# A change to a kernel

A Trainium2 kernel in Tile. Each change is traced through the code before it is run; then its result is given, and at the end why.

## The inputs

From the reference program:

~~~python
D_MODEL = 1024
BATCH = 1
SEQ = 512
DEPTH = 1
DEC_BATCH = 8
DEC_SEQ = 4
PAST_LEN = 4096
PAGE_SIZE = 128
HG_HEADS = 4
HG_DK = 128
HG_DV = 128
HG_CHUNK = 64
MLA_HEADS = 4
QK_NOPE = 128
QK_ROPE = 64
V_DIM = 128
Q_LORA = 768
KV_LORA = 256
ROPE_THETA = 10000.0
Q_BLOCK = 128
D_FF = 2816
EPS = 1e-6
HG_KW = HG_HEADS * HG_DK
HG_WIDTH = HG_HEADS * HG_DV
MLA_WIDTH = MLA_HEADS * V_DIM
MIX_WIDTH = HG_WIDTH + MLA_WIDTH
IN_SIZES = (HG_KW, HG_KW, HG_WIDTH, HG_WIDTH, Q_LORA, KV_LORA, QK_ROPE)
IN_WIDTH = sum(IN_SIZES)
IN_OFFSETS = [int(v) for v in np.cumsum(IN_SIZES)[:-1]]
N_NORMS = 6
kernel_name = "hymba_hgrn2_mla_macaron_step"
_drawn_inputs = setup_inputs
def setup_inputs(seed: int = 0) -> dict:
    key = jax.random.key(seed)
    ks = jax.random.split(key, 20)
    n_pages = PAST_LEN // PAGE_SIZE
    n_used = DEC_BATCH * n_pages
    n_pool = (5 * n_used) // 4
    nrm = lambda k, shape, s: jax.random.normal(k, shape, dtype=jnp.float32) * s
    page_table = jax.random.permutation(ks[5], n_pool)[:n_used].reshape(DEC_BATCH, n_pages).astype(jnp.int32)
    return {
        "x_prompt": nrm(ks[0], (BATCH, SEQ, D_MODEL), 1.0),
        "x_sample": nrm(ks[1], (DEC_BATCH, DEC_SEQ, D_MODEL), 1.0),
        "cache_kv_latent": nrm(ks[2], (DEPTH, n_pool, PAGE_SIZE, KV_LORA), 1.0),
        "cache_k_rope": nrm(ks[3], (DEPTH, n_pool, PAGE_SIZE, QK_ROPE), 1.0),
        "state_hgrn": nrm(ks[4], (DEPTH, DEC_BATCH, HG_HEADS, HG_DK, HG_DV), 0.5),
        "page_table": page_table,
        "hgrn_lb_logits": nrm(ks[6], (DEPTH + 1, HG_KW), 0.5),
        "norm_g": 1.0 + nrm(ks[7], (DEPTH, N_NORMS, D_MODEL), 0.1),
        "w_ffn_gate": nrm(ks[8], (DEPTH, 2, D_MODEL, D_FF), D_MODEL ** -0.5),
        "w_ffn_up": nrm(ks[9], (DEPTH, 2, D_MODEL, D_FF), D_MODEL ** -0.5),
        "w_ffn_down": nrm(ks[10], (DEPTH, 2, D_FF, D_MODEL), D_FF ** -0.5),
        "w_in": nrm(ks[11], (DEPTH, D_MODEL, IN_WIDTH), D_MODEL ** -0.5),
        "q_norm_g": 1.0 + nrm(ks[12], (DEPTH, Q_LORA), 0.1),
        "w_q_up": nrm(ks[13], (DEPTH, Q_LORA, MLA_HEADS, QK_NOPE + QK_ROPE), Q_LORA ** -0.5),
        "kv_norm_g": 1.0 + nrm(ks[14], (DEPTH, KV_LORA), 0.1),
        "w_kv_up": nrm(ks[15], (DEPTH, KV_LORA, MLA_HEADS, QK_NOPE + V_DIM), KV_LORA ** -0.5),
        "hg_norm_g": 1.0 + nrm(ks[16], (DEPTH, HG_DV), 0.1),
        "w_out": nrm(ks[17], (DEPTH, MIX_WIDTH, D_MODEL), MIX_WIDTH ** -0.5),
    }
def setup_inputs(seed=0):
    import zlib
    import numpy as np
    out = dict(_drawn_inputs(seed))
    spreads = {}
    factors = {'cache_k_rope': 3.51, 'q_norm_g': 3.498}
    for name, (base, spread) in spreads.items():
        noise = np.random.default_rng([zlib.crc32(name.encode()), seed]).standard_normal(out[name].shape)
        drawn = base * np.exp(spread * noise) if base else spread * noise
        out[name] = __import__('jax').numpy.asarray(drawn.astype(out[name].dtype))
    for name, factor in factors.items():
        out[name] = (out[name] * factor).astype(out[name].dtype)
    return out
~~~

## The kernel

This version passes the check below. Parts that the changes do not touch are left out, as marked.

~~~python
import numpy as np
from contextlib import ExitStack, contextmanager
import concourse.bass as bass
import concourse.tile as tile
from concourse import mybir
from concourse._compat import with_exitstack
F32 = mybir.dt.float32
F32R = mybir.dt.float32r
BF16 = mybir.dt.bfloat16
I32 = mybir.dt.int32
U8 = mybir.dt.uint8
AF = mybir.ActivationFunctionType
ALU = mybir.AluOpType
AX = mybir.AxisListType
P = 128
D = 1024
KD = D // P
TP = 512
NB = 8
NT = 4
TS = NB * NT
T = TP + TS
HS = (256, T - 256)
HM = max(HS)
DFF = 2816
NF = DFF // P
FCH = (((0, 8), (8, 7), (15, 7)), ((0, 6), (6, 6), (12, 5), (17, 5)))
NH = 4
R = 256
RD = 64
QL = 768
KQ = QL // P
PAST = 4096
PAGE = 128
NPG = PAST // PAGE
ROWS = 8
NBLK = PAST * NB // (P * ROWS)
EPS = 1e-6
SCALE = 1.0 / float(np.sqrt(192.0))
NEG = -1e30
STAG = 3
PTB, PEB, QNB = 2, 2, 1
QB, DRATE = 1, 0.9
KHB, CHB, STB = 2, 2, 1
NAT_D, NAT_N = 8, 8
POOL_D, POOL_M, POOL_N = 4, 4, 4
LEVELS = (64, 32, 16, 8, 4, 2, 1)
C_ID, C_COS, C_SIN, C_RST, C_CAUS, C_NEW, C_VB, C_P8 = np.cumsum([0, 128, T, T, T, 128, TS, NB]).tolist()
C_W = C_P8 + 1
V_QG, V_KVG, V_HGG, V_LB = 48, 54, 56, 57
V_N = 65
def _constants():
# ... lines 53 to 55 left out
    pos = np.concatenate([np.arange(TP), PAST + np.tile(np.arange(NT), NB)]).astype(np.float32)
# ... lines 57 to 83 left out
):
    nc = tc.nc
    sb = ctx.enter_context(tc.tile_pool(name="sb", bufs=1))
    act = ctx.enter_context(tc.tile_pool(name="act", bufs=1))
    pp = ctx.enter_context(tc.tile_pool(name="pp", bufs=1, space=bass.MemoryType.PSUM))
    dr = ctx.enter_context(tc.tile_pool(name="dr", bufs=1, space=bass.MemoryType.DRAM))
    cur = [sb]
    def table(name):
        tc.keep_in_program_order(nc.scalar.preload_act_table_set(name))
    halves = (slice(0, HS[0]), slice(HS[0], T))
    BOTH = (0, 1)
    def mk(shape, dt, tag, bufs=1, pool=None):
        return (pool or cur[-1]).tile(shape, dt, name=tag, tag=tag, bufs=bufs)
    @contextmanager
    def scope(name):
        with tc.tile_pool(name=name, bufs=1) as p_:
            cur.append(p_)
            yield p_
            cur.pop()
    def ps(name, tag="ps"):
        return pp.tile([P, 512], F32, name=name, tag=tag, bufs=4)
    def f32(ap):
        return ap.bitcast(F32)
    def actslot(name, x, dt=F32, shape=None):
        return mk(shape or [P, KD, HS[x]], dt, name + "ab"[x], pool=act)
    ident = mk([P, P], F32, "ident")
    nc.scalar.dma_start(ident, cf[:, C_ID : C_ID + P])
    h = [actslot("h", x) for x in BOTH]
    def hslices(lo, n):
        out = []
        for x in BOTH:
            o = halves[x].start
            a, b = max(lo, o), min(lo + n, halves[x].stop)
            if a < b:
                out.append((x, slice(a - o, b - o), slice(a - lo, b - lo)))
        return out
# ... lines 120 to 131 left out
    ones = mk([P, P], F32, "ones")
# ... lines 133 to 139 left out
    lb = mk([P, NH], F32, "lb")
    lb1 = mk([P, NH], F32, "lb1")
# ... lines 142 to 146 left out
    with scope("cst"):
# ... lines 148 to 162 left out
        nc.vector.tensor_scalar(out=lb1, in0=lb, scalar1=-0.5, scalar2=0.5, op0=ALU.mult, op1=ALU.add)
        nc.vector.tensor_tensor(lb, lb, lb1, op=ALU.add)
# ... lines 165 to 179 left out
        nc.gpsimd.tensor_copy(msk, mskf)
    def gcol(j):
        return gv[:, j : j + 1]
    def split(hi, lo, src):
        nc.scalar.copy(hi, src)
        nc.vector.tensor_tensor(lo, src, f32(hi), op=ALU.subtract)
    def tmp(tag, n, bufs=2, pool=sb):
        return mk([P, HM], F32, tag, bufs, pool=pool)[:, :n]
    def sumsq(srcs):
        n = srcs[0].shape[-1]
        acc = tmp("ssq", n)
        for k, s in enumerate(srcs):
            if k == 0:
                nc.scalar.activation(acc, s, AF.Square)
            else:
                q = tmp("sq1", n)
                nc.scalar.activation(q, s, AF.Square)
                nc.vector.tensor_tensor(acc, acc, q, op=ALU.add)
        return allsum(acc)
    def allsum(acc):
        pr = ps("pr")
        n = acc.shape[-1]
        nc.tensor.matmul(pr[:, :n], ones, acc, start=True, stop=True)
        return pr[:, :n]
    def rstd(out, ss, n, r=None):
        t = tmp("rs_t", out.shape[-1])
        if r is None:
            nc.scalar.activation(t, ss, AF.Ln, scale=1.0 / n, bias=epst)
            nc.scalar.activation(out, t, AF.Exp, scale=-0.5)
        else:
            nc.vector.tensor_tensor(t, r, r, op=ALU.mult)
            nc.vector.scalar_tensor_tensor(t, ss, 1.0 / n, t, op0=ALU.mult, op1=ALU.mult)
            nc.scalar.activation(t, t, AF.Ln, scale=1.0, bias=epst)
            nc.scalar.activation(t, t, AF.Exp, scale=-0.5)
            nc.vector.tensor_tensor(out, t, r, op=ALU.mult)
    def scaled_split(hi, lo, src, g):
        nc.scalar.mul(hi, src, g)
        nc.vector.scalar_tensor_tensor(lo, src, g, f32(hi), op0=ALU.mult, op1=ALU.subtract)
    def make_u(norm, x):
        h_ = actslot("uh", x, F32R)
        l_ = actslot("ul", x, F32R)
        r = tmp("rn" + "ab"[x], HS[x], 1)
        for k in range(KD):
            scaled_split(h_[:, k], l_[:, k], h[x][:, k], gcol(norm * 8 + k))
        rstd(r, sumsq([h[x][:, k] for k in range(KD)]), D)
        return h_, l_, r
    wcnt = [0, 0]
    def weight(srcs, kt, bufs=0):
        w = mk([P, 8, P], F32, "wraw", 3, pool=sb)
        if bufs:
            wh = mk([P, 8, P], F32R, "whx", bufs)
            wl = mk([P, 8, P], F32R, "wlx", bufs)
        else:
            wh = mk([P, 8, P], F32R, "wh", 2, pool=sb)
            wl = mk([P, 8, P], F32R, "wl", 2, pool=sb)
        n = P // len(srcs)
        for i, s in enumerate(srcs):
            nc.sync.dma_start(w[:, :kt, i * n : (i + 1) * n], s)
        wcnt[0] += 1
        nc.scalar.copy(wh[:, :kt], w[:, :kt])
        eng = nc.gpsimd if wcnt[1] and wcnt[0] % POOL_D < wcnt[1] else nc.vector
        eng.tensor_tensor(wl[:, :kt], w[:, :kt], f32(wh[:, :kt]), op=ALU.subtract)
        return wh, wl, kt
    def mm3(out, pairs):
        n = 0
        last = 3 * len(pairs) - 1
        for (ah, al), (bh, bl) in pairs:
            for a, b in ((ah, bh), (ah, bl), (al, bh)):
                nc.tensor.matmul(out, a, b, start=n == 0, stop=n == last)
                n += 1
    def gemm(wt, act_):
        wh, wl, kt = wt
        acc = ps("acc", "acc")
        n = act_[0].shape[-1]
        mm3(acc[:, :n], [((wh[:, k], wl[:, k]), (act_[0][:, k], act_[1][:, k])) for k in range(kt)])
        return acc[:, :n]
    def wcols(w, k0, kt, c0, n=P):
        return w[k0 * P : (k0 + kt) * P, c0 : c0 + n].rearrange("(k p) f -> p k f", p=P)
    def scale_sq(acc, mT, d, g, norm):
        q = acc if d == 0 else tmp("sq1", acc.shape[-1])
        nc.scalar.activation(q, mT[:, d], AF.Square)
        if d:
            nc.vector.tensor_tensor(acc, acc, q, op=ALU.add)
        nc.scalar.mul(mT[:, d], mT[:, d], g[:, norm * 8 + d : norm * 8 + d + 1])
    def post(x, mT, acc, r):
        s = tmp("s_post", HS[x])
        rstd(s, allsum(acc), D, r)
        for k in range(0, KD, 2):
            ks = slice(k, k + 2)
            nc.vector.tensor_tensor(mT[:, ks], mT[:, ks], s[:, None, :].broadcast_to([P, 2, HS[x]]), op=ALU.mult)
            nc.vector.tensor_tensor(h[x][:, ks], h[x][:, ks], mT[:, ks], op=ALU.add)
    def ffn(i, n_pre, n_post, xs):
        u = {x: make_u(n_pre, x) for x in xs}
        r2 = {}
        for x in xs:
            r2[x] = tmp("rh" + "ab"[x], HS[x], 1, cur[-1])
            nc.vector.tensor_scalar_mul(r2[x], u[x][2], 0.5)
        mT = {x: actslot("m", x) for x in xs}
        for c, (f0, nf) in enumerate(FCH[i]):
            hh = {x: mk([P, FCH[i][0][1], HS[x]], F32R, "hh" + "ab"[x]) for x in xs}
            hl = {x: mk([P, FCH[i][0][1], HS[x]], F32R, "hl" + "ab"[x]) for x in xs}
            for j in range(nf):
                f = f0 + j
                wg_ = weight([wcols(w_g[i], 0, KD, f * P)], KD)
                ga = {x: gemm(wg_, u[x]) for x in xs}
                wu_ = weight([wcols(w_u[i], 0, KD, f * P)], KD)
                up = {x: gemm(wu_, u[x]) for x in xs}
                for x in xs:
                    s = tmp("sil", HS[x], 3, cur[-1])
                    t = tmp("sit", HS[x], 2, cur[-1])
                    nc.vector.tensor_tensor(s, ga[x], r2[x], op=ALU.mult)
                    nc.scalar.activation(t, s, AF.Tanh)
                    nc.vector.scalar_tensor_tensor(s, t, 1.0, s, op0=ALU.add, op1=ALU.mult)
                    nc.vector.tensor_tensor(s, s, up[x], op=ALU.mult)
                    split(hh[x][:, j], hl[x][:, j], s)
                yield
            last = c == len(FCH[i]) - 1
            if last:
                table("natural_log_exp_and_others")
                sacc = {x: tmp("ssm" + "ab"[x], HS[x], 1, cur[-1]) for x in xs}
            groups = [(d,) for d in range(KD)] if not last or len(xs) == 1 else [(d,) for d in range(KD - STAG)] + [tuple(range(KD - STAG, KD))]
            for grp in groups:
                wts = {d: weight([wcols(w_d[i], f0, nf, d * P)], nf, bufs=STAG if len(grp) > 1 else 0) for d in grp}
                for x in xs:
                    for d in grp:
                        acc = gemm(wts[d], (hh[x], hl[x]))
                        if c == 0:
                            nc.scalar.copy(mT[x][:, d], acc)
                        else:
                            nc.vector.tensor_tensor(mT[x][:, d], mT[x][:, d], acc, op=ALU.add)
                        if last:
                            scale_sq(sacc[x], mT[x], d, gq, n_post)
                yield
        for x in xs:
            post(x, mT[x], sacc[x], u[x][2])
    with scope("ffn0"):
        for _ in ffn(0, 0, 1, BOTH):
            pass
    wcnt[1] = POOL_M
    U = [make_u(2, x) for x in BOTH]
    hsp = [dr.tile([P, KD, HS[x]], F32, name="hsp%d" % x, tag="hsp%d" % x) for x in BOTH]
    for x in BOTH:
        nc.sync.dma_start(hsp[x], h[x])
    oT = [actslot("m", x) for x in BOTH]
    def unspill(x):
        h[x] = actslot("h", x)
        nc.sync.dma_start(h[x], hsp[x])
    dK = ctx.enter_context(tc.tile_pool(name="dk", bufs=1))
    qsT = mk([P, 3, NB, NT, NH], F32, "qsT", pool=dK)
    kss = mk([P, 3, TS], F32, "kss", pool=dK)
    cns = mk([TS, R], F32, "cns", pool=dK)
    q2 = qsT.rearrange("p j b t h -> p j (b t h)")
    def project(x):
        unspill(x)
        oh = actslot("uh", x, F32R)
        ol = actslot("ul", x, F32R)
        for k in range(KD):
            split(oh[:, k], ol[:, k], oT[x][:, k])
        mT = actslot("m", x)
        sacc = tmp("ssp", HS[x], 1, dK)
        for d in range(KD):
            acc = gemm(weight([wcols(w_o, 0, KD, d * P)], KD), (oh, ol))
            nc.scalar.copy(mT[:, d], acc)
            scale_sq(sacc, mT, d, gv, 3)
            yield
        post(x, mT, sacc, None)
    def store(x):
        for i in range(5):
            n = P if i < 4 else TS
            for x_, src, dst in hslices(i * P, n):
                if x_ != x:
                    continue
                m = src.stop - src.start
                yt = mk([P, D], F32, "yt", 2)
                for q in range(2):
                    py = ps("py")
                    for k in range(4):
                        nc.tensor.transpose(py[:m, k * P : (k + 1) * P], h[x][:, 4 * q + k, src], ident)
                    nc.scalar.copy(yt[:m, q * 512 : (q + 1) * 512], py[:m])
                nc.sync.dma_start(y_p[i * P + dst.start : i * P + dst.stop, :] if i < 4 else y_s, yt[:m])
    with scope("mix"):
        Kh = mk([P, 3, T], F32R, "ha", pool=act)
        Kl = mk([P, 3, T], F32R, "hb", pool=act)
# ... lines 363 to 365 left out
        Cnh = mk([P, 4, R], F32R, "Cnh")
        Cnl = mk([P, 4, R], F32R, "Cnl")
        qh = [mk([P, KQ, HS[x]], F32R, "qh%d" % x) for x in BOTH]
        ql = [mk([P, KQ, HS[x]], F32R, "ql%d" % x) for x in BOTH]
        s_q = [mk([P, HS[x]], F32, "s_q%d" % x) for x in BOTH]
        def zgemm(srcs):
            w = weight(srcs, KD)
            return [gemm(w, U[x]) for x in BOTH]
        def rope(dst, src):
            sw = mk([P, T], F32, "rp_sw")
            for a in range(4):
                b = a ^ 1
                nc.scalar.copy(sw[32 * a : 32 * a + 32], src[32 * b : 32 * b + 32])
            nc.vector.tensor_tensor(sw, sw, sinT, op=ALU.mult)
            nc.vector.tensor_tensor(dst, src, cosT, op=ALU.mult)
            nc.vector.tensor_tensor(dst, dst, sw, op=ALU.add)
        with scope("kv"):
            zc = mk([P, 2, T], F32, "zc")
            s_kv = mk([P, T], F32, "s_kv")
            for j in range(2):
                a = zgemm([wcols(w_in, 0, KD, 2816 + j * P)])
                for x, hs in enumerate(halves):
                    nc.scalar.copy(zc[:, j, hs], a[x])
            a = zgemm([wcols(w_in, 0, KD, 3072, RD)] * 2)
            krz = mk([P, T], F32, "krz")
            krT = mk([P, T], F32, "krT")
            for x, hs in enumerate(halves):
                nc.vector.tensor_tensor(krz[:, hs], a[x], U[x][2], op=ALU.mult)
            ssqa = [mk([P, HS[x]], F32, "ssqq%d" % x) for x in BOTH]
            def cq(j):
                a = zgemm([wcols(w_in, 0, KD, 2048 + j * P)])
                for x in BOTH:
                    scaled_split(qh[x][:, j], ql[x][:, j], a[x], gcol(V_QG + j))
                    q = tmp("sq1", HS[x])
                    nc.scalar.activation(ssqa[x] if j == 0 else q, a[x], AF.Square)
                    if j:
                        nc.vector.tensor_tensor(ssqa[x], ssqa[x], q, op=ALU.add)
            for j in range(3):
                cq(j)
            for x, hs in enumerate(halves):
                rstd(s_kv[:, hs], sumsq([zc[:, j, hs] for j in range(2)]), R, U[x][2])
            ckT = mk([P, 2, T], F32, "ckT")
            for j in range(2):
                nc.vector.scalar_tensor_tensor(ckT[:, j], zc[:, j], gcol(V_KVG + j), s_kv, op0=ALU.mult, op1=ALU.mult)
                split(Kh[:, j], Kl[:, j], ckT[:, j])
            rope(krT, krz)
            split(Kh[:, 2], Kl[:, 2], krT)
            for j in range(3, KQ):
                cq(j)
            for x in BOTH:
                rstd(s_q[x], allsum(ssqa[x]), QL, U[x][2])
            for i in range(5):
                n = P if i < 4 else TS
                po = ps("po")
                for j, (s, m) in enumerate(((ckT[:, 0], P), (ckT[:, 1], P), (krT[0:RD], RD))):
                    nc.tensor.transpose(po[:n, j * P : j * P + m], s[:, i * P : i * P + n], ident[:m, :m])
                cn = mk([P, R + RD], F32, "cn", 2)
                nc.scalar.copy(cn[:n], po[:n, : R + RD])
                if i < 4:
                    split(Cnh[:, i], Cnl[:, i], cn[:, :R])
                else:
                    nc.vector.tensor_copy(cns, cn[:n, :R])
                dst = (ckv_p[i * P : (i + 1) * P], kr_p[i * P : (i + 1) * P]) if i < 4 else (ckv_s, kr_s)
                nc.sync.dma_start(dst[0], cn[:n, :R])
                nc.sync.dma_start(dst[1], cn[:n, R:])
            for j in range(2):
                nc.vector.tensor_copy(kss[:, j], ckT[:, j, TP:])
            nc.vector.tensor_copy(kss[0:RD, 2], krT[0:RD, TP:])
        def hgrn(hd):
            def zcol(z, off):
                a = zgemm([wcols(w_in, 0, KD, off + hd * P)])
                for x, hs in enumerate(halves):
                    nc.vector.tensor_tensor(z[:, hs], a[x], U[x][2], op=ALU.mult)
# ... lines 439 to 441 left out
            nc.scalar.activation(sg, q, AF.Tanh, scale=0.5)
            nc.vector.scalar_tensor_tensor(q, sg, 1.0, q, op0=ALU.add, op1=ALU.mult)
# ... lines 444 to 447 left out
            nc.scalar.activation(f, k, AF.Tanh, scale=0.5)
            nc.vector.tensor_scalar(out=f, in0=f, scalar1=lb1[:, hd : hd + 1], scalar2=lb[:, hd : hd + 1], op0=ALU.mult, op1=ALU.add)
            nc.vector.tensor_scalar(out=k, in0=f, scalar1=-0.5, scalar2=0.5, op0=ALU.mult, op1=ALU.add)
# ... lines 451 to 466 left out
            nc.scalar.activation(sg, gt, AF.Tanh, scale=0.5)
            nc.vector.scalar_tensor_tensor(gt, sg, 1.0, gt, op0=ALU.add, op1=ALU.mult)
            A = mk([P, 4, P], F32, "g_A")
# ... lines 470 to 472 left out
            for l, m in enumerate(LEVELS + (0,)):
                if m:
                    n = (T if m <= 2 else TP) // (2 * m)
                    E = mk([P, T], F32, "g_E", 2)
                    X = mk([P, T], F32, "g_X", 2)
                    def v4(t):
                        return t[:, : n * 2 * m].rearrange("p (n t m) -> p n t m", t=2, m=m)
# ... lines 480 to 505 left out
            nc.vector.scalar_tensor_tensor(k, k, 2.0, kd, op0=ALU.mult, op1=ALU.mult)
# ... lines 507 to 515 left out
            nc.vector.tensor_scalar_mul(q, q, 0.5)
# ... lines 517 to 520 left out
            S = None
            for c in range(4):
# ... lines 523 to 533 left out
                S = S2
# ... lines 535 to 554 left out
        with scope("hg"):
# ... lines 556 to 559 left out
            hgc = mk([P, 1], F32, "hgc")
            nc.vector.tensor_scalar_mul(hgc, gcol(V_HGG), 0.5)
            for hd in range(NH):
                hgrn(hd)
        with scope("at2"):
# ... lines 565 to 568 left out
            wkv = actslot("uh", 1, F32, [P, 2, 1024])
            nc.sync.dma_start(wkv, w_kv.rearrange("(k p) f -> p k f", p=P))
            for g in range(2):
                pu = ps("pu")
                for i in range(2):
                    for j in range(2):
                        nc.tensor.transpose(pu[:, (2 * i + j) * P : (2 * i + j + 1) * P], wkv[:, j, (2 * g + i) * 256 : (2 * g + i) * 256 + P], ident)
                split(ukh[:, 2 * g : 2 * g + 2, :], ukl[:, 2 * g : 2 * g + 2, :], pu.rearrange("p (h r) -> p h r", h=2))
            wv = wkv.rearrange("p k (h c) -> p k h c", h=NH)[:, :, :, P:]
            for j in range(2):
                split(uvh[:, j], uvl[:, j], wv[:, j])
# ... lines 580 to 582 left out
            Q = [(qh[x], ql[x]) for x in BOTH]
            with scope("rp"):
# ... lines 585 to 595 left out
            att = ExitStack()
            att.enter_context(scope("at3"))
            qlt = {}
            def prep(hd, x):
                w = weight([wq[:, :, hd, :P]], KQ)
                a = gemm(w, Q[x])
                n = HS[x]
                qn = tmp("qn", n, 1, cur[-1])
                qnh = mk([P, HM], F32R, "qnh", QNB)[:, :n]
                qnl = mk([P, HM], F32R, "qnl", QNB)[:, :n]
                nc.vector.tensor_tensor(qn, a, s_q[x], op=ALU.mult)
                split(qnh, qnl, qn)
                if hd % 2 == 0:
                    qlt[x, hd // 2] = actslot(("ul", "uh")[hd // 2], 1, F32R, [P, 2, 2, 2, n])
                qlr = qlt[x, hd // 2][:, hd % 2]
                for j in range(2):
                    a = ps("acc", "acc")
                    js = slice(j * P, (j + 1) * P)
                    mm3(a[:, :n], [((ukh[:, hd, js], ukl[:, hd, js]), (qnh, qnl))])
                    split(qlr[:, 0, j], qlr[:, 1, j], a[:, :n])
                    if x == 1:
                        nc.scalar.copy(qsT[:, j, :, :, hd], a[:, n - TS : n].rearrange("p (b t) -> p b t", b=NB))
            def soft(hd, x):
# ... lines 619 to 623 left out
                for qt in (q0, q0 + 1):
                    qs = slice(qt * P, (qt + 1) * P)
                    ls = slice((qt - q0) * P, (qt - q0 + 1) * P)
                    N = (qt + 1) * P
# ... lines 628 to 640 left out
                for qt in (q0, q0 + 1):
                    N = (qt + 1) * P
# ... lines 643 to 679 left out
            def flush():
                for g in pend:
                    next(g, None)
                pend.clear()
            def attend(hd, x, mid=None):
                sv = soft(hd, x)
                if mid:
                    mid()
                flush()
                v = value(hd, x, sv)
                next(v)
                pend.append(v)
# ... lines 692 to 697 left out
            for hd in range(NH):
                attend(hd, 1, (lambda: prep(hd + 2, 1)) if hd < 2 else None)
                for _ in range(2):
                    next(pj, None)
            flush()
            for _ in pj:
                pass
            att.close()
    with scope("dec"):
# ... lines 707 to 713 left out
        def decode_prep():
            for j in range(10):
                for g in range(4):
                    src = q2[(j % 4) * 32 : (j % 4) * 32 + 32, j // 4]
                    if g % 2:
                        nc.scalar.copy(qrep[g * 32 : g * 32 + 32, j], src)
                    else:
                        nc.vector.tensor_copy(qrep[g * 32 : g * 32 + 32, j], src)
# ... lines 722 to 750 left out
        slots = ("uhb", "ulb", "hb")
        def decode():
            for b in range(NB):
# ... lines 754 to 758 left out
                for i in range(2):
# ... lines 760 to 814 left out
                    for c in range(16):
                        if c % 2 == 0:
                            ch = mk([P, 2, R], F32R, "ch", CHB)
                            cl = mk([P, 2, R], F32R, "cl", CHB)
# ... lines 819 to 856 left out
        wcnt[1] = POOL_N
        decode_prep()
        decode_new()
        ga, gb = decode(), ffn(1, 4, 5, (0,))
# ... lines 861 to 869 left out
        for _ in ga:
            pass
        decode_end()
        gp = project(1)
        while gp or gb:
            if gb and next(gb, gb) is gb:
                gb = None
            if gp and next(gp, gp) is gp:
                gp = None
    wcnt[1] = 0
    with scope("fin"):
        store(0)
        for _ in ffn(1, 4, 5, (1,)):
            pass
        store(1)
_OUTS = [
# ... lines 886 to 911 left out
def kernel(**inputs):
# ... lines 913 to 917 left out
    args = [nc.dram_tensor(n, a.shape, mybir.dt.from_np(a.dtype), kind="ExternalInput").ap() for n, a in arrays.items()]
    for i, (shape, _) in enumerate(_OUTS):
        args.append(nc.dram_tensor(f"out_{i}", shape, F32, kind="ExternalOutput").ap())
# ... lines 921 to 925 left out
~~~

## The check

Each version is built for the chip and then run in the instruction-level simulator with its race detector on. The run must end, and the outputs must be finite and agree with the reference within bounds. A version can fail by a data race, a semaphore race, a deadlock, NaN or inf, wrong values, a read of memory that it has not written, or a refusal by the build. The simulator fills memory that was never written with NaN and refuses most reads of bytes that still belong to an earlier tile. Tile gives a tile its slot at its first write; tiles of one tag take their slots in the order in which the code first writes them, while other ready work may be reordered; a deadlock over slots is found when the kernel is built.

## Change 1, to the kernel above

~~~diff
--- before.py
+++ after.py
@@ -38,12 +38,18 @@
 EPS = 1e-6
 SCALE = 1.0 / float(np.sqrt(192.0))
 NEG = -1e30
-STAG = 3
+STAG = 4
+PJ, PJU = ((0, 0, 0, 0), (2, 2, 2, 9)), 0
+NPS, PRT = {"ps": 4, "acc": 4, "pr": 1}, "ps"
+USQ, PPOOL = (), 2
+JOBS = (0, 1, 2, 6, 7, 8, 3, 4, 5)
+CQ, NST = (0, 0, 0, 0, 2), 3
+FILL = (3, (), 8)
 PTB, PEB, QNB = 2, 2, 1
-QB, DRATE = 1, 0.9
-KHB, CHB, STB = 2, 2, 1
+QB, DRATE = 1, 0.8
+KHB, STB = 2, 1
 NAT_D, NAT_N = 8, 8
-POOL_D, POOL_M, POOL_N = 4, 4, 4
+POOL_D, POOL_M, POOL_N, POOL_E, POOL_F = 4, 4, 4, 0, 4
 LEVELS = (64, 32, 16, 8, 4, 2, 1)
 C_ID, C_COS, C_SIN, C_RST, C_CAUS, C_NEW, C_VB, C_P8 = np.cumsum([0, 128, T, T, T, 128, TS, NB]).tolist()
 C_W = C_P8 + 1
@@ -88,20 +94,19 @@
     pp = ctx.enter_context(tc.tile_pool(name="pp", bufs=1, space=bass.MemoryType.PSUM))
     dr = ctx.enter_context(tc.tile_pool(name="dr", bufs=1, space=bass.MemoryType.DRAM))
     cur = [sb]
-    def table(name):
-        tc.keep_in_program_order(nc.scalar.preload_act_table_set(name))
+    nc.scalar.preload_act_table_set("natural_log_exp_and_others")
     halves = (slice(0, HS[0]), slice(HS[0], T))
     BOTH = (0, 1)
     def mk(shape, dt, tag, bufs=1, pool=None):
         return (pool or cur[-1]).tile(shape, dt, name=tag, tag=tag, bufs=bufs)
     @contextmanager
     def scope(name):
-        with tc.tile_pool(name=name, bufs=1) as p_:
+        with tc.tile_pool(name=name, bufs=1, reuse_waits="tile") as p_:
             cur.append(p_)
             yield p_
             cur.pop()
     def ps(name, tag="ps"):
-        return pp.tile([P, 512], F32, name=name, tag=tag, bufs=4)
+        return pp.tile([P, 512], F32, name=name, tag=tag, bufs=NPS[tag])
     def f32(ap):
         return ap.bitcast(F32)
     def actslot(name, x, dt=F32, shape=None):
@@ -160,8 +165,7 @@
         nc.vector.tensor_tensor(lbm, lbe[:, :NH], lbe[:, NH:], op=ALU.add)
         nc.vector.reciprocal(lbm, lbm)
         nc.vector.tensor_tensor(lb, lbe[:, :NH], lbm, op=ALU.mult)
-        nc.vector.tensor_scalar(out=lb1, in0=lb, scalar1=-0.5, scalar2=0.5, op0=ALU.mult, op1=ALU.add)
-        nc.vector.tensor_tensor(lb, lb, lb1, op=ALU.add)
+        nc.vector.tensor_scalar(out=lb1, in0=lb, scalar1=-1.0, scalar2=1.0, op0=ALU.mult, op1=ALU.add)
         pt_sb = mk([P, NBLK], I32, "pt_sb")
         nc.scalar.dma_start(pt_sb, ptl)
         p8 = mk([P, 1], F32, "p8")
@@ -185,7 +189,15 @@
         nc.vector.tensor_tensor(lo, src, f32(hi), op=ALU.subtract)
     def tmp(tag, n, bufs=2, pool=sb):
         return mk([P, HM], F32, tag, bufs, pool=pool)[:, :n]
-    def sumsq(srcs):
+    def sumsq_pe(srcs):
+        n = srcs[0].shape[-1]
+        pr = ps("pr", PRT)
+        for k, s in enumerate(srcs):
+            q = tmp("sq1", n)
+            nc.scalar.activation(q, s, AF.Square)
+            nc.tensor.matmul(pr[:, :n], ones, q, start=k == 0, stop=k == len(srcs) - 1)
+        return pr[:, :n]
+    def sumsq(srcs, eng=None):
         n = srcs[0].shape[-1]
         acc = tmp("ssq", n)
         for k, s in enumerate(srcs):
@@ -194,10 +206,10 @@
             else:
                 q = tmp("sq1", n)
                 nc.scalar.activation(q, s, AF.Square)
-                nc.vector.tensor_tensor(acc, acc, q, op=ALU.add)
+                (eng or nc.vector).tensor_tensor(acc, acc, q, op=ALU.add)
         return allsum(acc)
     def allsum(acc):
-        pr = ps("pr")
+        pr = ps("pr", PRT)
         n = acc.shape[-1]
         nc.tensor.matmul(pr[:, :n], ones, acc, start=True, stop=True)
         return pr[:, :n]
@@ -221,14 +233,14 @@
         r = tmp("rn" + "ab"[x], HS[x], 1)
         for k in range(KD):
             scaled_split(h_[:, k], l_[:, k], h[x][:, k], gcol(norm * 8 + k))
-        rstd(r, sumsq([h[x][:, k] for k in range(KD)]), D)
+        rstd(r, (sumsq_pe if norm in USQ else sumsq)([h[x][:, k] for k in range(KD)]), D)
         return h_, l_, r
     wcnt = [0, 0]
     def weight(srcs, kt, bufs=0):
         w = mk([P, 8, P], F32, "wraw", 3, pool=sb)
         if bufs:
-            wh = mk([P, 8, P], F32R, "whx", bufs)
-            wl = mk([P, 8, P], F32R, "wlx", bufs)
+            wh = mk([P, 8, P], F32R, "whx", STAG, pool=st)
+            wl = mk([P, 8, P], F32R, "wlx", STAG, pool=st)
         else:
             wh = mk([P, 8, P], F32R, "wh", 2, pool=sb)
             wl = mk([P, 8, P], F32R, "wl", 2, pool=sb)
@@ -264,20 +276,29 @@
     def post(x, mT, acc, r):
         s = tmp("s_post", HS[x])
         rstd(s, allsum(acc), D, r)
+        yield
         for k in range(0, KD, 2):
             ks = slice(k, k + 2)
-            nc.vector.tensor_tensor(mT[:, ks], mT[:, ks], s[:, None, :].broadcast_to([P, 2, HS[x]]), op=ALU.mult)
-            nc.vector.tensor_tensor(h[x][:, ks], h[x][:, ks], mT[:, ks], op=ALU.add)
-    def ffn(i, n_pre, n_post, xs):
-        u = {x: make_u(n_pre, x) for x in xs}
+            eng = nc.gpsimd if KD - k <= PPOOL else nc.vector
+            eng.tensor_tensor(mT[:, ks], mT[:, ks], s[:, None, :].broadcast_to([P, 2, HS[x]]), op=ALU.mult)
+            eng.tensor_tensor(h[x][:, ks], h[x][:, ks], mT[:, ks], op=ALU.add)
+    def sigmoid(out, z):
+        nc.scalar.activation(out, z, AF.Exp, scale=-1.0)
+        nc.scalar.activation(out, out, AF.Ln, bias=ones[:, :1])
+        nc.scalar.activation(out, out, AF.Exp, scale=-1.0)
+    def ffn(i, n_pre, n_post, xs, after=None, pre=None):
+        pool = cur[-1]
+        yield
+        u = pre or {x: make_u(n_pre, x) for x in xs}
         r2 = {}
         for x in xs:
-            r2[x] = tmp("rh" + "ab"[x], HS[x], 1, cur[-1])
-            nc.vector.tensor_scalar_mul(r2[x], u[x][2], 0.5)
+            r2[x] = u[x][2]
+        yield
         mT = {x: actslot("m", x) for x in xs}
+        ends = []
         for c, (f0, nf) in enumerate(FCH[i]):
-            hh = {x: mk([P, FCH[i][0][1], HS[x]], F32R, "hh" + "ab"[x]) for x in xs}
-            hl = {x: mk([P, FCH[i][0][1], HS[x]], F32R, "hl" + "ab"[x]) for x in xs}
+            hh = {x: mk([P, FCH[i][0][1], HS[x]], F32R, "hh" + "ab"[x], pool=pool) for x in xs}
+            hl = {x: mk([P, FCH[i][0][1], HS[x]], F32R, "hl" + "ab"[x], pool=pool) for x in xs}
             for j in range(nf):
                 f = f0 + j
                 wg_ = weight([wcols(w_g[i], 0, KD, f * P)], KD)
@@ -285,21 +306,20 @@
                 wu_ = weight([wcols(w_u[i], 0, KD, f * P)], KD)
                 up = {x: gemm(wu_, u[x]) for x in xs}
                 for x in xs:
-                    s = tmp("sil", HS[x], 3, cur[-1])
-                    t = tmp("sit", HS[x], 2, cur[-1])
+                    s = tmp("sil", HS[x], 3, pool)
+                    t = tmp("sit", HS[x], 2, pool)
                     nc.vector.tensor_tensor(s, ga[x], r2[x], op=ALU.mult)
-                    nc.scalar.activation(t, s, AF.Tanh)
-                    nc.vector.scalar_tensor_tensor(s, t, 1.0, s, op0=ALU.add, op1=ALU.mult)
+                    sigmoid(t, s)
+                    nc.vector.tensor_tensor(s, s, t, op=ALU.mult)
                     nc.vector.tensor_tensor(s, s, up[x], op=ALU.mult)
                     split(hh[x][:, j], hl[x][:, j], s)
                 yield
             last = c == len(FCH[i]) - 1
             if last:
-                table("natural_log_exp_and_others")
-                sacc = {x: tmp("ssm" + "ab"[x], HS[x], 1, cur[-1]) for x in xs}
+                sacc = {x: tmp("ssm" + "ab"[x], HS[x], 1, pool) for x in xs}
             groups = [(d,) for d in range(KD)] if not last or len(xs) == 1 else [(d,) for d in range(KD - STAG)] + [tuple(range(KD - STAG, KD))]
             for grp in groups:
-                wts = {d: weight([wcols(w_d[i], f0, nf, d * P)], nf, bufs=STAG if len(grp) > 1 else 0) for d in grp}
+                wts = {d: weight([wcols(w_d[i], f0, nf, d * P)], nf, bufs=len(grp) > 1) for d in grp}
                 for x in xs:
                     for d in grp:
                         acc = gemm(wts[d], (hh[x], hl[x]))
@@ -309,20 +329,28 @@
                             nc.vector.tensor_tensor(mT[x][:, d], mT[x][:, d], acc, op=ALU.add)
                         if last:
                             scale_sq(sacc[x], mT[x], d, gq, n_post)
+                    if last and grp is groups[-1]:
+                        ends.append((x, post(x, mT[x], sacc[x], u[x][2])))
+                        next(ends[-1][1])
                 yield
-        for x in xs:
-            post(x, mT[x], sacc[x], u[x][2])
+        for x, p in ends:
+            next(p, None)
+            if after:
+                after(x)
+    stg = ExitStack()
+    st = stg.enter_context(tc.tile_pool(name="st", bufs=1, side="right", reuse_waits="tile"))
     with scope("ffn0"):
-        for _ in ffn(0, 0, 1, BOTH):
+        U = [None, None]
+        hsp = [dr.tile([P, KD, HS[x]], F32, name="hsp%d" % x, tag="hsp%d" % x) for x in BOTH]
+        def pre_mix(x):
+            nc.sync.dma_start(hsp[x], h[x])
+            U[x] = make_u(2, x)
+        for _ in ffn(0, 0, 1, BOTH, pre_mix):
             pass
     wcnt[1] = POOL_M
-    U = [make_u(2, x) for x in BOTH]
-    hsp = [dr.tile([P, KD, HS[x]], F32, name="hsp%d" % x, tag="hsp%d" % x) for x in BOTH]
-    for x in BOTH:
-        nc.sync.dma_start(hsp[x], h[x])
     oT = [actslot("m", x) for x in BOTH]
     def unspill(x):
-        h[x] = actslot("h", x)
+        h[x] = mk([P, KD, HS[x]], F32, ("q0", "hb")[x], pool=act)
         nc.sync.dma_start(h[x], hsp[x])
     dK = ctx.enter_context(tc.tile_pool(name="dk", bufs=1))
     qsT = mk([P, 3, NB, NT, NH], F32, "qsT", pool=dK)
@@ -335,6 +363,7 @@
         ol = actslot("ul", x, F32R)
         for k in range(KD):
             split(oh[:, k], ol[:, k], oT[x][:, k])
+        yield
         mT = actslot("m", x)
         sacc = tmp("ssp", HS[x], 1, dK)
         for d in range(KD):
@@ -342,7 +371,7 @@
             nc.scalar.copy(mT[:, d], acc)
             scale_sq(sacc, mT, d, gv, 3)
             yield
-        post(x, mT, sacc, None)
+        yield from post(x, mT, sacc, None)
     def store(x):
         for i in range(5):
             n = P if i < 4 else TS
@@ -359,18 +388,46 @@
                 nc.sync.dma_start(y_p[i * P + dst.start : i * P + dst.stop, :] if i < 4 else y_s, yt[:m])
     with scope("mix"):
         Kh = mk([P, 3, T], F32R, "ha", pool=act)
-        Kl = mk([P, 3, T], F32R, "hb", pool=act)
+        zkv = mk([P, 3, T], F32, "hb", pool=act)
+        zc, krz = zkv[:, :2], zkv[:, 2]
         trig = mk([P, 2, T], F32, "trig")
         nc.scalar.dma_start(trig, cf[:, C_COS : C_COS + 2 * T].rearrange("p (i t) -> p i t", i=2))
         cosT, sinT = trig[:, 0], trig[:, 1]
         Cnh = mk([P, 4, R], F32R, "Cnh")
         Cnl = mk([P, 4, R], F32R, "Cnl")
-        qh = [mk([P, KQ, HS[x]], F32R, "qh%d" % x) for x in BOTH]
-        ql = [mk([P, KQ, HS[x]], F32R, "ql%d" % x) for x in BOTH]
+        q0 = mk([P, 2, KQ, HS[0]], F32R, "q0", pool=act)
+        q1 = mk([P, 2, KQ, HS[1]], F32R, "q1")
+        qh, ql = (q0[:, 0], q1[:, 0]), (q0[:, 1], q1[:, 1])
         s_q = [mk([P, HS[x]], F32, "s_q%d" % x) for x in BOTH]
         def zgemm(srcs):
             w = weight(srcs, KD)
             return [gemm(w, U[x]) for x in BOTH]
+        def cq(j, a, x):
+            scaled_split(qh[x][:, j], ql[x][:, j], a, gcol(V_QG + j))
+            q = tmp("sq1", HS[x])
+            nc.scalar.activation(s_q[x] if j == 0 else q, a, AF.Square)
+            if j:
+                nc.vector.tensor_tensor(s_q[x], s_q[x], q, op=ALU.add)
+        def kvz(j, a, x):
+            nc.scalar.copy(zkv[:, j, halves[x]], a)
+        def job(i):
+            if i < KQ:
+                return [wcols(w_in, 0, KD, 2048 + i * P)], cq, i
+            i -= KQ
+            if i < 2:
+                return [wcols(w_in, 0, KD, 2816 + i * P)], kvz, i
+            return [wcols(w_in, 0, KD, 3072, RD)] * 2, kvz, i
+        jobs = iter(JOBS)
+        def more(n):
+            for i in [i for _, i in zip(range(n), jobs)]:
+                srcs, ev, j = job(i)
+                for x, a in enumerate(zgemm(srcs)):
+                    ev(j, a, x)
+        first = [(weight(srcs, KD, True), ev, j) for srcs, ev, j in (job(next(jobs)) for _ in range(NST))]
+        for x in BOTH:
+            for w, ev, j in first:
+                ev(j, gemm(w, U[x]), x)
+        stg.close()
         def rope(dst, src):
             sw = mk([P, T], F32, "rp_sw")
             for a in range(4):
@@ -379,58 +436,6 @@
             nc.vector.tensor_tensor(sw, sw, sinT, op=ALU.mult)
             nc.vector.tensor_tensor(dst, src, cosT, op=ALU.mult)
             nc.vector.tensor_tensor(dst, dst, sw, op=ALU.add)
-        with scope("kv"):
-            zc = mk([P, 2, T], F32, "zc")
-            s_kv = mk([P, T], F32, "s_kv")
-            for j in range(2):
-                a = zgemm([wcols(w_in, 0, KD, 2816 + j * P)])
-                for x, hs in enumerate(halves):
-                    nc.scalar.copy(zc[:, j, hs], a[x])
-            a = zgemm([wcols(w_in, 0, KD, 3072, RD)] * 2)
-            krz = mk([P, T], F32, "krz")
-            krT = mk([P, T], F32, "krT")
-            for x, hs in enumerate(halves):
-                nc.vector.tensor_tensor(krz[:, hs], a[x], U[x][2], op=ALU.mult)
-            ssqa = [mk([P, HS[x]], F32, "ssqq%d" % x) for x in BOTH]
-            def cq(j):
-                a = zgemm([wcols(w_in, 0, KD, 2048 + j * P)])
-                for x in BOTH:
-                    scaled_split(qh[x][:, j], ql[x][:, j], a[x], gcol(V_QG + j))
-                    q = tmp("sq1", HS[x])
-                    nc.scalar.activation(ssqa[x] if j == 0 else q, a[x], AF.Square)
-                    if j:
-                        nc.vector.tensor_tensor(ssqa[x], ssqa[x], q, op=ALU.add)
-            for j in range(3):
-                cq(j)
-            for x, hs in enumerate(halves):
-                rstd(s_kv[:, hs], sumsq([zc[:, j, hs] for j in range(2)]), R, U[x][2])
-            ckT = mk([P, 2, T], F32, "ckT")
-            for j in range(2):
-                nc.vector.scalar_tensor_tensor(ckT[:, j], zc[:, j], gcol(V_KVG + j), s_kv, op0=ALU.mult, op1=ALU.mult)
-                split(Kh[:, j], Kl[:, j], ckT[:, j])
-            rope(krT, krz)
-            split(Kh[:, 2], Kl[:, 2], krT)
-            for j in range(3, KQ):
-                cq(j)
-            for x in BOTH:
-                rstd(s_q[x], allsum(ssqa[x]), QL, U[x][2])
-            for i in range(5):
-                n = P if i < 4 else TS
-                po = ps("po")
-                for j, (s, m) in enumerate(((ckT[:, 0], P), (ckT[:, 1], P), (krT[0:RD], RD))):
-                    nc.tensor.transpose(po[:n, j * P : j * P + m], s[:, i * P : i * P + n], ident[:m, :m])
-                cn = mk([P, R + RD], F32, "cn", 2)
-                nc.scalar.copy(cn[:n], po[:n, : R + RD])
-                if i < 4:
-                    split(Cnh[:, i], Cnl[:, i], cn[:, :R])
-                else:
-                    nc.vector.tensor_copy(cns, cn[:n, :R])
-                dst = (ckv_p[i * P : (i + 1) * P], kr_p[i * P : (i + 1) * P]) if i < 4 else (ckv_s, kr_s)
-                nc.sync.dma_start(dst[0], cn[:n, :R])
-                nc.sync.dma_start(dst[1], cn[:n, R:])
-            for j in range(2):
-                nc.vector.tensor_copy(kss[:, j], ckT[:, j, TP:])
-            nc.vector.tensor_copy(kss[0:RD, 2], krT[0:RD, TP:])
         def hgrn(hd):
             def zcol(z, off):
                 a = zgemm([wcols(w_in, 0, KD, off + hd * P)])
@@ -439,15 +444,15 @@
             q = mk([P, T], F32, "g_q", 2)
             sg = mk([P, T], F32, "g_sg")
             zcol(q, 0)
-            nc.scalar.activation(sg, q, AF.Tanh, scale=0.5)
-            nc.vector.scalar_tensor_tensor(q, sg, 1.0, q, op0=ALU.add, op1=ALU.mult)
+            sigmoid(sg, q)
+            nc.vector.tensor_tensor(q, q, sg, op=ALU.mult)
             f = mk([P, T], F32, "g_f", 2)
             k = mk([P, T], F32, "g_k", 2)
             b = mk([P, T], F32, "g_b")
             zcol(k, 512)
-            nc.scalar.activation(f, k, AF.Tanh, scale=0.5)
+            sigmoid(f, k)
             nc.vector.tensor_scalar(out=f, in0=f, scalar1=lb1[:, hd : hd + 1], scalar2=lb[:, hd : hd + 1], op0=ALU.mult, op1=ALU.add)
-            nc.vector.tensor_scalar(out=k, in0=f, scalar1=-0.5, scalar2=0.5, op0=ALU.mult, op1=ALU.add)
+            nc.vector.tensor_scalar(out=k, in0=f, scalar1=-1.0, scalar2=1.0, op0=ALU.mult, op1=ALU.add)
             nc.scalar.activation(f, f, AF.Ln)
             nc.vector.tensor_tensor_scan(b, rst, f, 0.0, op0=ALU.mult, op1=ALU.add)
             v = mk([P, T], F32, "g_f", 2)
@@ -464,8 +469,8 @@
             gt = mk([P, T], F32, "g_g")
             zcol(gt, 1536)
             sg = mk([P, T], F32, "g_sg")
-            nc.scalar.activation(sg, gt, AF.Tanh, scale=0.5)
-            nc.vector.scalar_tensor_tensor(gt, sg, 1.0, gt, op0=ALU.add, op1=ALU.mult)
+            sigmoid(sg, gt)
+            nc.vector.tensor_tensor(gt, gt, sg, op=ALU.mult)
             A = mk([P, 4, P], F32, "g_A")
             As = mk([TS, TS], F32, "g_As")
             nc.gpsimd.memset(A, 0.0)
@@ -503,7 +508,7 @@
                 bv = b[:, lo : lo + n * m].rearrange("p (n m) -> p n m", m=m)
                 nc.vector.tensor_tensor(kd[:, lo : lo + n * m].rearrange("p (n m) -> p n m", m=m), bv[:, :, m - 1 : m].broadcast_to([P, n, m]), bv, op=ALU.subtract)
             nc.scalar.activation(kd, kd, AF.Exp)
-            nc.vector.scalar_tensor_tensor(k, k, 2.0, kd, op0=ALU.mult, op1=ALU.mult)
+            nc.vector.tensor_tensor(k, k, kd, op=ALU.mult)
             kn = mk([P, 4, P], F32, "g_kn")
             tp = ps("tp")
             for c in range(4):
@@ -513,7 +518,6 @@
             nc.tensor.transpose(tp[:TS, :P], k[:, TP:], ident)
             ks = mk([TS, P], F32, "g_ks")
             nc.scalar.copy(ks, tp[:TS, :P])
-            nc.vector.tensor_scalar_mul(q, q, 0.5)
             S0 = mk([P, NB, P], F32, "g_S0")
             nc.sync.dma_start(S0, state[:, hd].rearrange("b k v -> k b v"))
             ob = mk([P, T], F32, "g_o")
@@ -557,31 +561,48 @@
             nc.scalar.dma_start(rst, cf[:, C_RST : C_RST + T])
             vblk = mk([TS, NB], F32, "vblk")
             nc.scalar.dma_start(vblk, cf[:TS, C_VB : C_VB + NB])
-            hgc = mk([P, 1], F32, "hgc")
-            nc.vector.tensor_scalar_mul(hgc, gcol(V_HGG), 0.5)
+            hgc = gcol(V_HGG)
             for hd in range(NH):
                 hgrn(hd)
+                more(CQ[hd])
         with scope("at2"):
             uvr = mk([P, 2, 2, NH, P], F32R, "uvr")
             uvh, uvl = uvr[:, 0], uvr[:, 1]
             ukr = mk([P, 2, NH, R], F32R, "ukr")
             ukh, ukl = ukr[:, 0], ukr[:, 1]
-            wkv = actslot("uh", 1, F32, [P, 2, 1024])
-            nc.sync.dma_start(wkv, w_kv.rearrange("(k p) f -> p k f", p=P))
-            for g in range(2):
-                pu = ps("pu")
-                for i in range(2):
-                    for j in range(2):
-                        nc.tensor.transpose(pu[:, (2 * i + j) * P : (2 * i + j + 1) * P], wkv[:, j, (2 * g + i) * 256 : (2 * g + i) * 256 + P], ident)
-                split(ukh[:, 2 * g : 2 * g + 2, :], ukl[:, 2 * g : 2 * g + 2, :], pu.rearrange("p (h r) -> p h r", h=2))
-            wv = wkv.rearrange("p k (h c) -> p k h c", h=NH)[:, :, :, P:]
-            for j in range(2):
-                split(uvh[:, j], uvl[:, j], wv[:, j])
             qrh = mk([P, 2, T], F32R, "qrh")
             qrl = mk([P, 2, T], F32R, "qrl")
             wq = w_q.rearrange("(k p) (h c) -> p k h c", p=P, c=192)
             Q = [(qh[x], ql[x]) for x in BOTH]
-            with scope("rp"):
+            with scope("kv"):
+                wkv = mk([P, 2, 1024], F32, "wkv")
+                nc.sync.dma_start(wkv, w_kv.rearrange("(k p) f -> p k f", p=P))
+                more(CQ[4])
+                s_kv = mk([P, T], F32, "s_kv")
+                krT = mk([P, T], F32, "krT")
+                for x, hs in enumerate(halves):
+                    nc.vector.tensor_tensor(krz[:, hs], krz[:, hs], U[x][2], op=ALU.mult)
+                for x, hs in enumerate(halves):
+                    rstd(s_kv[:, hs], sumsq([zc[:, j, hs] for j in range(2)]), R, U[x][2])
+                rope(krT, krz)
+                ckT = mk([P, 2, T], F32, "ckT")
+                for j in range(2):
+                    nc.vector.scalar_tensor_tensor(ckT[:, j], zc[:, j], gcol(V_KVG + j), s_kv, op0=ALU.mult, op1=ALU.mult)
+                Kl = mk([P, 3, T], F32R, "hb", pool=act)
+                for j in range(3):
+                    split(Kh[:, j], Kl[:, j], ckT[:, j] if j < 2 else krT)
+                for g in range(2):
+                    pu = ps("pu")
+                    for i in range(2):
+                        for j in range(2):
+                            nc.tensor.transpose(pu[:, (2 * i + j) * P : (2 * i + j + 1) * P], wkv[:, j, (2 * g + i) * 256 : (2 * g + i) * 256 + P], ident)
+                    split(ukh[:, 2 * g : 2 * g + 2, :], ukl[:, 2 * g : 2 * g + 2, :], pu.rearrange("p (h r) -> p h r", h=2))
+                wv = wkv.rearrange("p k (h c) -> p k h c", h=NH)[:, :, :, P:]
+                for j in range(2):
+                    split(uvh[:, j], uvl[:, j], wv[:, j])
+                more(9)
+                for x in BOTH:
+                    rstd(s_q[x], allsum(s_q[x]), QL, U[x][2])
                 for g in range(2):
                     w = weight([wq[:, :, 2 * g + i, P:] for i in range(2)], KQ)
                     a = [gemm(w, Q[x]) for x in BOTH]
@@ -593,6 +614,24 @@
                     split(qrh[:, g], qrl[:, g], qr)
                     for i in range(2):
                         nc.scalar.copy(qsT[0:RD, 2, :, :, 2 * g + i], qr[i * RD : (i + 1) * RD, TP:].rearrange("p (b t) -> p b t", b=NB))
+                cna = mk([P, 5, R + RD], F32, "uha", pool=act)
+                for i in range(5):
+                    n = P if i < 4 else TS
+                    po = ps("po")
+                    for j, (s, m) in enumerate(((ckT[:, 0], P), (ckT[:, 1], P), (krT[0:RD], RD))):
+                        nc.tensor.transpose(po[:n, j * P : j * P + m], s[:, i * P : i * P + n], ident[:m, :m])
+                    cn = cna[:, i]
+                    nc.scalar.copy(cn[:n], po[:n, : R + RD])
+                    if i < 4:
+                        split(Cnh[:, i], Cnl[:, i], cn[:, :R])
+                    else:
+                        nc.vector.tensor_copy(cns, cn[:n, :R])
+                    dst = (ckv_p[i * P : (i + 1) * P], kr_p[i * P : (i + 1) * P]) if i < 4 else (ckv_s, kr_s)
+                    nc.sync.dma_start(dst[0], cn[:n, :R])
+                    nc.sync.dma_start(dst[1], cn[:n, R:])
+                for j in range(2):
+                    nc.vector.tensor_copy(kss[:, j], ckT[:, j, TP:])
+                nc.vector.tensor_copy(kss[0:RD, 2], krT[0:RD, TP:])
             att = ExitStack()
             att.enter_context(scope("at3"))
             qlt = {}
@@ -695,14 +734,29 @@
                 attend(hd, 0, (lambda: prep(hd - 2, 1)) if hd >= 2 else None)
             flush()
             pj = project(0)
+            next(pj)
+            def mid(hd):
+                if hd < 2:
+                    prep(hd + 2, 1)
+                for _ in range(PJ[0][hd]):
+                    next(pj, None)
             for hd in range(NH):
-                attend(hd, 1, (lambda: prep(hd + 2, 1)) if hd < 2 else None)
-                for _ in range(2):
+                attend(hd, 1, lambda: mid(hd))
+                for _ in range(PJ[1][hd]):
                     next(pj, None)
+            if PJU:
+                u4 = make_u(4, 0)
             flush()
-            for _ in pj:
-                pass
+            if not PJU:
+                u4 = make_u(4, 0)
             att.close()
+    def start(g):
+        next(g)
+        return g
+    ffa = ExitStack()
+    ffa.enter_context(scope("ffa"))
+    gb = ffn(1, 4, 5, (0,), pre={0: u4})
+    next(gb)
     with scope("dec"):
         o3 = mk([P, 3, 2, P], F32, "o3")
         L3 = mk([P, 3, P], F32, "L3")
@@ -711,6 +765,8 @@
         for q in qbd:
             nc.gpsimd.memset(f32(q), 0.0)
         qrep = mk([P, 10, P], F32, "qrep")
+        cbs = mk([P, 2, 2, 2, R], F32R, "cbs"), mk([P, 2, 2, 2, R], F32R, "hb", pool=act)
+        cbuf = [cbs[i % 2][:, i // 2] for i in range(4)]
         def decode_prep():
             for j in range(10):
                 for g in range(4):
@@ -748,7 +804,7 @@
             for j in range(2):
                 nc.tensor.matmul(o[:, j * P : (j + 1) * P], cns[:, j * P : (j + 1) * P], pnT, start=True, stop=True)
             nc.vector.tensor_copy(o3[:, 2], o.rearrange("p (j q) -> p j q", j=4)[:, :2])
-        slots = ("uhb", "ulb", "hb")
+        slots = ("uhb", "ulb", "ha")
         def decode():
             for b in range(NB):
                 q = qbd[b % QB]
@@ -814,8 +870,7 @@
                     o = ps("o")
                     for c in range(16):
                         if c % 2 == 0:
-                            ch = mk([P, 2, R], F32R, "ch", CHB)
-                            cl = mk([P, 2, R], F32R, "cl", CHB)
+                            ch, cl = (cbuf[(c // 2) % 4][:, i] for i in range(2))
                             split(ch, cl, craws[c // 8][:, c % 8 : c % 8 + 2])
                         last = c == 15
                         nc.tensor.matmul(o[:32, :R], pq[:, c], ch[:, c % 2], start=c == 0, stop=False, skip_group_check=True)
@@ -857,7 +912,7 @@
         wcnt[1] = POOL_N
         decode_prep()
         decode_new()
-        ga, gb = decode(), ffn(1, 4, 5, (0,))
+        ga = decode()
         na, nb = 4 * 16, int((22 + 32) * DRATE)
         ia = ib = 0
         while ia < na:
@@ -870,18 +925,32 @@
         for _ in ga:
             pass
         decode_end()
+    wcnt[1] = POOL_E
+    def tail_a():
+        yield from gb
+        store(0)
+    with scope("fin"):
+        gB = ffn(1, 4, 5, (1,))
+        next(gB)
+        ta = tail_a()
+        def fill(n):
+            for _ in range(n):
+                next(ta, None)
         gp = project(1)
-        while gp or gb:
-            if gb and next(gb, gb) is gb:
-                gb = None
-            if gp and next(gp, gp) is gp:
-                gp = None
-    wcnt[1] = 0
-    with scope("fin"):
-        store(0)
-        for _ in ffn(1, 4, 5, (1,)):
+        next(gp)
+        fill(FILL[0])
+        for d, _ in enumerate(gp):
+            fill(d in FILL[1])
+        next(gB)
+        wcnt[1] = POOL_F
+        fill(FILL[2])
+        wcnt[1] = POOL_E
+        for _ in ta:
+            pass
+        for _ in gB:
             pass
         store(1)
+    ffa.close()
 _OUTS = [
     ((TP, D), (1, TP, D)), ((TS, D), (NB, NT, D)),
     ((TP, R), (1, 1, TP, R)), ((TP, RD), (1, 1, TP, RD)), ((NH, P, P), (1, 1, NH, P, P)),
~~~

### Trace

1. Hunks, in order.
- Constants: STAG 4, PJ, NPS, PRT, USQ, PPOOL, JOBS, CQ, NST, FILL and DRATE; CHB is removed.
- `table` becomes one preload; scopes gain `reuse_waits="tile"`; `ps` takes its count from NPS.
- `lb1` becomes 1-lb, and `lb` stays plain.
- `sumsq_pe` is added, and `allsum` uses tag PRT.
- `weight` stages `whx`/`wlx` in pool `st`.
- `post` becomes a generator with a GpSimd share; `sigmoid` uses Exp/Ln/Exp; `ffn` gains leading yields, `pre` and `after`.
- `st` is opened on the right side; `pre_mix` spills `h[x]` and forms `U[x]`.
- `unspill` uses tags `q0` and `hb`; `project` gains yields.
- Mix: `zkv` takes tag `hb`, `q0` goes in `act`, and a job list with `more(n)` replaces direct calls.
- The old `kv` scope is removed. HGRN loses its factors of 2.
- at2 holds the new `kv` scope, with `Kl` on tag `hb` and `cna` on `uha`.
- Projection and FFN are interleaved; `cbs` replaces `ch`/`cl`; decode slots become uhb, ulb, ha; the tail is rearranged.

2. PSUM. `NPS` gives "ps" 4 and "acc" 4. PRT is "ps", so tag "pr" is never created. Each tile is 512 fp32, one 2 KiB bank, and 4 + 4 = 8 banks. USQ is empty, so `sumsq_pe` is never called. This closes.

3. Staging. The last group in ffn0 is d = 4..7, four weights, with four slots each of `whx` and `wlx`. Mix then takes three more (NST = 3), whose slots come free when the FFN gemms end. `wraw` has three slots, and each is released after its own split, before any gemm of the group is needed. `stg.close()` follows the last gemm on `first`. Later ffn calls have one x, so `len(grp) > 1` is false and `st` is not touched after its close. This closes.

4. `post` split in two. `next(ends[-1][1])` runs `rstd(s, allsum(acc), D, r)`, and `s_post` has two slots for x = 0 and 1. The second `next` runs k = 0, 2, 4 on Vector and k = 6 on GpSimd (8-6 <= 2). Its operands mT, s and h are all SBUF, so the Trainium skill's rule that GpSimd cannot touch PSUM is kept. `pre_mix(x)` reads `h[x]` after those adds. `make_u(2, x)` reuses `rna`/`rnb`, whose old value was last read by that `rstd`. This closes.

5. Arithmetic. Is a factor lost? FFN: s·sigmoid(s), against half-scaled s·(1+tanh s). Equal. Gate: f = lb + (1-lb)·sig, k = 1-f. Formerly q was doubled and k halved, with 2.0 and 0.5 restored later; all four factors go together, and `hgc` loses its 0.5. The tanh and sigmoid forms agree. Parts of `hgrn` are left out, but the printed factors balance.

6. Job list, by hand. KQ = 6. `job(0..5)` are the q columns, `job(6)` and `job(7)` give `kvz` with j = 0 and 1, and `job(8)` gives `[wcols(w_in, 0, KD, 3072, RD)] * 2, kvz, 2`. JOBS is 0, 1, 2, 6, 7, 8, 3, 4, 5. `first` takes three: 0, 1, 2. `s_q[x]` is started by j = 0, as it must be. In `more`, `zip(range(n), jobs)` asks `range` first, so it consumes exactly n and loses no job.

7. Trips of `more`. After heads 0, 1, 2, 3: `more(CQ[hd])` is `more(0)` each time, and nothing is taken. In at2, `more(CQ[4])` is `more(2)` and takes 6 and 7. These write `zkv[:, 0]` and `zkv[:, 1]` through `nc.scalar.copy(zkv[:, j, halves[x]], a)`. Job 8 stays in the iterator until `more(9)`.

8. Who has written `krz` before its first read? `zc, krz = zkv[:, :2], zkv[:, 2]`. Right after `more(CQ[4])` stands `nc.vector.tensor_tensor(krz[:, hs], krz[:, hs], U[x][2], op=ALU.mult)`. Its input is `zkv[:, 2]`, bytes 4352 to 6527 of the tile per partition, for hs = 0:256 and 256:544. The only other writer is `kvz(2, ...)`, from job 8. The old code ran the 3072 gemm before its multiply; that block is removed and its replacement comes later. Could an omitted line run it? `more`, `zkv` and `jobs` are new names, and omitted lines are unchanged code, so none can call them. The read has no producer.

9. What do those bytes hold? The `hb` slot held `h[1]`, 9216 bytes, so the span lies where the old tile was. `zkv` has its slot from its first write (job 6), but its third plane is unwritten. Nothing orders a valid value in front of this read on any schedule: Tile tracks program order, and the job 8 copy is a later write, which must wait for the read.

10. Does the late job make a build deadlock first? `Kl = mk(..., "hb", pool=act)` has one slot, shared with `zkv`, whose accessors include the job 8 copies inside `more(9)`, written after Kl's splits. Kl's first subtraction must wait for those copies. Do they need Kl? Their chain is the `wraw` DMA, the `wh` copy, the `wl` subtraction, the gemm into "acc" and the ACT copy. None reads Kl or waits for a tile blocked behind it, and the `pu` splits use other tiles. Ready work may pass the blocked subtraction, so no closed cycle is shown. A stricter order would make it one; this remains a possible competing outcome.

11. Remaining places, briefly. `cna` on `uha` comes after `more(9)`, the last user of `U[0][0]`; 6400 bytes fit 8192. `q0` (12288 bytes) is read by `prep(hd, 0)` before `unspill(0)` replaces it. PJ gives 2+2+2+9 = 15 steps after the first `next(pj)`, and `project` needs 10, so `make_u(4, 0)` sees a finished `h[0]`. `cbs` on `hb` follows the attention reads of Kl, and slot `ha` follows those of Kh. `project(1)` takes `hb` after decode. `decode` is partly left out; the printed `cbuf` index (c // 2) % 4 stays within four. No other fault shows.

12. Weighing. The certain fault is the rope-key plane read by the `krz` multiply before job 8 writes it, because CQ[4] is 2 where three kv jobs must be complete. It occurs on every schedule. The reuse of `hb` by `Kl` ahead of job 8 is a second fault, which could become a build-time deadlock only if the scheduler could not pass the blocked write. The forecast is a read of memory never written.

Verdict before the run: it reads memory that it has not written, or goes out of bounds (chance of passing: 3 in 100).

### Result

The version read memory that it had not written, or went out of bounds.

~~~text
RuntimeError: Attempt to read data for sbuf tensor hb_4717 (id: 414) accessed memory that's potentially conflicting with
  - hb_70 (line 101, id: 8)
~~~

## Trying a fix

Step 8 found it. `hb_4717` fits `zkv`, whose slot held `h[1]`, the likely `hb_70` of line 101. `CQ[4]` = 2 runs jobs 6 and 7 only; the `krz` multiply reads plane 2 before job 8. Three jobs are needed there.

~~~diff
--- before.py
+++ after.py
@@ -44,5 +44,5 @@
 USQ, PPOOL = (), 2
 JOBS = (0, 1, 2, 6, 7, 8, 3, 4, 5)
-CQ, NST = (0, 0, 0, 0, 2), 3
+CQ, NST = (0, 0, 0, 0, 3), 3
 FILL = (3, (), 8)
 PTB, PEB, QNB = 2, 2, 1
~~~

With 3, `more(CQ[4])` runs jobs 6, 7 and 8, so all three planes of `zkv` are written before the multiply and before `Kl` takes tag `hb`. `more(9)` then runs the q columns 3, 4 and 5 and nothing else. No tile or byte is added. What remains is a fault in the later interleaving of projection, decode and FFN, or in left-out lines, that the early stop hid; the printed lines show none. Chance of passing: 88 in 100.

The patched version passed the check.

The patched version passed, so three jobs at `CQ[4]` are enough and the build finds a slot order with them; it was not run on a chip. The patch cures the fault: it moves job 8 to where its plane is needed and adds no wait beyond that. It takes nothing else from the change, and the printed code shows no other place to mend. The two versions differ only in where job 8 is drawn, and of the tiles of tag `hb` job 8 writes only `zkv`, so the pass bears out the match of `hb_4717` with `zkv`.

## Why change 1 failed

The deciding rule is the check's: most reads of bytes that still belong to an earlier tile are refused, and the `krz` multiply's read is one of them. `zkv` gets its slot with its first write, but that makes only the bytes written its own.

Before the change, `krz` was a tile of its own, and the multiply that wrote it took `a[x]` straight from the 3072 gemm a few lines above. No count could part the two.

A chip would be harmed too (not run). By the code's order `rope(krT, krz)` uses the stale residual before job 8 produces the rope key, so `krT`, `Kh[:, 2]` and the `kr_p` and `kr_s` outputs are wrong.

The trace in hindsight. Steps 7, 8 and 9 decided it and hold: the job count by hand, the search for a producer of `zkv[:, 2]`, and the old owner of its bytes.

The result settles step 10's doubt: the simulator reported a read, so the build found no slot deadlock over `Kl`. Step 12 calls that reuse a second fault; the run does not show it to be one. The patched version does not have that order, because all three kv jobs stand before the first write of `Kl`.

Step 11 rested partly on left-out lines: the calls of `prep(hd, 0)`, the attention reads of `Kh` and `Kl`, and the slot uses in `decode`. Step 5 did so for part of `hgrn`. The pass of the patched version bears both out as far as the check reaches.

To carry over. When work is moved into a shared job list drawn in counted portions, run the iterator by hand up to each reader and check that the job writing every plane read has already been drawn, above all where the tile reuses another tile's tag.
